# A change to a kernel

A Trainium2 kernel in raw Bass. Each change is traced through the code before it is run; then its result is given, and at the end why.

## The inputs

From the reference program:

~~~python
D_MODEL = 1024
BATCH = 1
SEQ = 128
DEPTH = 2
DEC_BATCH = 1
DEC_SEQ = 512
PAST_LEN = 128
GRID_W = 64
Q_BLOCK = 128
ROPE_BASE = 10000.0
NORM_EPS = 1e-6
HA = 4
DA = 64
HB = 4
NOPE = 64
ROPE_B = 32
VB = 128
Q_LORA = 192
KV_LORA = 128
HC = 8
NC = 64
W_LORA = 64
A_LORA = 64
G_LORA = 128
WKV_LN_EPS = 64e-5
WKV_DECAY_SCALE = 0.606531
HD = 8
PD = 64
G_SSM = 2
NS = 64
CHUNK = 128
D_INNER = HD * PD
CONV_CH = D_INNER + 2 * G_SSM * NS
F_FF = 2816
A_COLS = 3 * HA * 2 * DA
B_COLS = Q_LORA + KV_LORA + ROPE_B
C_COLS = 3 * HC * NC + 2 * W_LORA + 2 * A_LORA + G_LORA
D_COLS = D_INNER + CONV_CH + HD
MIX_WIDTH = HA * 2 * DA + HB * VB
kernel_name = 'hybrid_diffusion_trunk_step'
~~~

The reference program's inputs, by name, type and shape:

~~~text
x_prompt: float32 [1, 128, 1024]
x_sample: float32 [1, 512, 1024]
cache_l0_k: float32 [1, 4, 128, 128]
cache_l0_v: float32 [1, 4, 128, 128]
cache_l0_ckv: float32 [1, 128, 128]
cache_l0_kpe: float32 [1, 128, 32]
state_l1_wkv_fwd: float32 [1, 8, 64, 64]
state_l1_wkv_bwd: float32 [1, 8, 64, 64]
state_l1_ssm_fwd: float32 [1, 8, 64, 64]
state_l1_ssm_bwd: float32 [1, 8, 64, 64]
c: float32 [1, 1024]
c_ctx: float32 [1024]
ada_w_0: float32 [1024, 6144]
ada_b_0: float32 [6144]
norm1_0: float32 [1024]
norm2_0: float32 [1024]
ffn_up_0: float32 [1024, 5632]
ffn_conv_w_0: float32 [3, 5632]
ffn_conv_b_0: float32 [5632]
ffn_down_0: float32 [2816, 1024]
l0_w_in: float32 [1024, 1888]
l0_lambda_q1: float32 [64]
l0_lambda_k1: float32 [64]
l0_lambda_q2: float32 [64]
l0_lambda_k2: float32 [64]
l0_subln: float32 [128]
l0_q_norm: float32 [192]
l0_w_uq: float32 [192, 384]
l0_kv_norm: float32 [128]
l0_w_ukv: float32 [128, 768]
l0_w_out: float32 [1024, 1024]
ada_w_1: float32 [1024, 6144]
ada_b_1: float32 [6144]
norm1_1: float32 [1024]
norm2_1: float32 [1024]
ffn_up_1: float32 [1024, 5632]
ffn_conv_w_1: float32 [3, 5632]
ffn_conv_b_1: float32 [5632]
ffn_down_1: float32 [2816, 1024]
l1_w_in: float32 [1024, 3208]
l1_mu: float32 [1920]
l1_w0: float32 [2, 512]
l1_w2: float32 [2, 64, 512]
l1_a0: float32 [2, 512]
l1_a2: float32 [2, 64, 512]
l1_g2: float32 [128, 512]
l1_k_k: float32 [512]
l1_k_a: float32 [512]
l1_r_k: float32 [8, 64]
l1_ln_w: float32 [512]
l1_ln_b: float32 [512]
l1_conv_w: float32 [3, 768]
l1_conv_b: float32 [768]
l1_A_log: float32 [2, 8]
l1_dt_bias: float32 [2, 8]
l1_D: float32 [2, 8]
l1_gnorm: float32 [512]
l1_w_out: float32 [1024, 1024]
norm_f: float32 [1024]
~~~

## The kernel

This version passes the check below. Parts that the changes do not touch are left out, as marked.

~~~python
import math
from contextlib import ExitStack
import numpy as np
import concourse.bass as bass
from concourse import mybir
F32 = mybir.dt.float32
F32R = mybir.dt.float32r
ALU = mybir.AluOpType
ACT = mybir.ActivationFunctionType
AXX = mybir.AxisListType.X
P = 128
D = 1024
KT = D // P
NL, NP_, NPAST = 512, 128, 128
NT = NL + NP_
# ... lines 16 to 32 left out
def param_columns():
    at, n = {}, 0
    for name, w in ([("cond", 2 * KT)] +
# ... lines 36 to 43 left out
    return at, n
def const_columns():
    at, n = {}, 0
    for name, w in (("ident", P), ("blk", P), ("rotA", P), ("rotB", P), ("cosA", NL), ("sinA", NL),
                    ("cosB", NL), ("sinB", NL), ("gmask", 2 * P), ("wmask", 2 * P), ("wlev", 12 * 64),
                    ("id64", 64), ("reset65", 650), ("reset", NT), ("selh", 8 * P), ("selr", 4 * P)):
        at[name] = (n, w)
        n += w
    return at, n
def build(nc, t_in, t_out):
    PC, NPAR = param_columns()
    CC, NCON = const_columns()
    ctx = ExitStack()
    with ctx:
        def sb(name, n, dt=F32):
            return ctx.enter_context(nc.sbuf_tensor(name, [P, n], dt))
        def sem(name):
            return ctx.enter_context(nc.semaphore(name))
        ps_all = ctx.enter_context(nc.psum_tensor("ps", [P, 8 * 512], F32))
        def bank(b, n=512, p0=0, p1=P):
            return ps_all[p0:p1, 512 * b:512 * b + n]
        place = {}
        def placed(name, n):
            place[name] = -(-nc.sbuf_base // 32) * 32
            return sb(name, n)
        def rounded(name, over, at, n):
            return nc.alloc_sbuf_tensor_at(name, [P, n], F32R, offset=place[over] + 4 * at)
        ring = placed("ring", RING * SLOT)
        h_b = sb("h", KT * NT)
        merged_b = placed("merged", KT * NT)
        par = sb("par", NPAR)
        mods = sb("mods", 2 * 96)
        geff = sb("geff", 4 * 16)
        ones = sb("ones", P)
        ident = sb("ident", P)
        blk = sb("blk", P)
# ... lines 80 to 86 stand in the diff
            def take(n):
                a = work[:, pos[0]:pos[0] + n]
                pos[0] += n
                assert pos[0] <= WN, (pos[0], WN)
                return a
            return take
        take0 = area(0)
        hn_b = take0(KT * NT)
        W0 = KT * NT
        def tile(buf, t, a=0, b=NT, n=NT):
            return buf[:, t * n + a:t * n + b]
        h = lambda t, a=0, b=NT: tile(h_b, t, a, b)
        hn = lambda t, a=0, b=NT: tile(hn_b, t, a, b)
        merged = lambda t, a=0, b=NT: tile(merged_b, t, a, b)
        def pc(name, i=0, w=1, p0=0, p1=P):
            return par[p0:p1, PC[name] + i:PC[name] + i + w]
        blocks = []
        def kblock(src, c0, c1):
            return [(src[:, c0:c1].rearrange("(k p) c -> p k c", p=P), KT, 0, c1 - c0, c1 - c0)]
        IN_CUTS = [(c, c + 256) for c in range(1920, 2944, 256)] + [(2944, 3208)] + \
            [(c, min(c + 256, 1920)) for c in range(0, 1920, 256)]
        def plan():
            def ada(l, b):
                blocks.append(("ada", kblock(t_in[f"ada_w_{l}"], 512 * b, 512 * b + 512)))
            for l in range(2):
                if l == 0:
                    for b in range(ADA_FIRST):
                        ada(0, b)
                win = t_in[f"l{l}_w_in"]
                cuts = ((0, 512), (512, 1024), (1536, 1888), (1024, 1536)) if l == 0 else \
                    IN_CUTS
                for a, b in cuts:
                    blocks.append(("win", kblock(win, a, b)))
                if l == 0:
                    for n in range(ADA_FIRST, 24):
                        ada(n // 12, n % 12)
# ... lines 123 to 147 left out
        def sg(name):
            if name not in S:
                S[name] = sem(name)
            return S[name]
        phase = sem("phase_left")
        phase_no = [0, 0, 0, 0]
        def leave_phase(eng, who):
            phase_no[who] += 1
            eng.drain().then_inc(phase, 1)
            eng.wait_ge(phase, 4 * phase_no[who])
        PE_, ACT_, DVE_, POOL_ = range(4)
        class Chain:
            def __init__(self, eng, name):
                self.eng, self.sem, self.n = eng, sg(name), 0
            def __call__(self, ins):
                self.n += 1
                ins.then_inc(self.sem, 1)
                self.eng.wait_ge(self.sem, self.n)
        def mm(pe, out, lhsT, rhs, first=True, last=True):
            return pe.matmul(out, lhsT, rhs, start=first, stop=last)
        def project(pe, pair, lhs, rhs, nk, p1=P, toks=SEG, p0=0, before=None):
            for k in range(nk):
                if before is not None:
                    before(k)
                for a, b in toks:
                    ins = mm(pe, ps_all[p0:p1, 1024 * pair + a:1024 * pair + b], lhs(k), rhs(k, a, b),
                             k == 0, k == nk - 1)
            return ins
        def pair_ap(pair, a=0, b=NT, p0=0, p1=P):
            return ps_all[p0:p1, 1024 * pair + a:1024 * pair + b]
        def spair(pair, a=0, b=NT, p0=0, p1=P):
            o = 1024 * pair + 512 - NT // 2
            return ps_all[p0:p1, o + a:o + b]
        def project_split(pe, pair, wh, wl, xh, xl, nk, before=None, p1=P):
            for k in range(nk):
                if before is not None:
                    before(k)
                for w, x in ((wh, xh), (wh, xl), (wl, xh)):
                    for a, b in HALF:
                        ins = mm(pe, spair(pair, a, b, 0, p1), w(k), x(k, a, b), k == 0 and w is wh and x is xh,
                                 k == nk - 1 and w is wl)
# ... lines 189 to 195 stand in the diff
                ada_w[n] = next_block(pe)
# ... lines 197 to 204 stand in the diff
        def ada_turn(pe, n):
            pe.wait_ge(sg("ada_rowed"), n + 1)
# ... lines 207 to 217 stand in the diff
            dve.tensor_tensor(mods[:, 8 * n:8 * n + 8].rearrange("p (m c) -> p m c", c=2),
                              bank(ada_cols_bank(n), 8).rearrange("p (m c) -> p m c", c=2),
                              pc(f"ada_b{l}", 4 * b, 4).unsqueeze(2).to_broadcast([P, 4, 2]), ALU.add)\
                .then_inc(sg("ada_taken"), 1)
        def ada_gain(dve, l, i, ch):
            md = mods[:, 96 * l:96 * l + 96].rearrange("p (m c) -> p m c", c=2)
            g = geff[:, 16 * (2 * l + i):16 * (2 * l + i) + 16].rearrange("p (m c) -> p m c", c=2)
            ch(dve.tensor_scalar(g, md[:, 24 * i + 8:24 * i + 16, :], 1.0, None, ALU.add))
            ch(dve.tensor_tensor(g, g, pc(f"norm{i + 1}{l}", 0, KT).unsqueeze(2).to_broadcast([P, KT, 2]), ALU.mult))
        def mod(l, part, t, c):
            o = 96 * l + 2 * (8 * part + t) + c
            return mods[:, o:o + 1]
        def norm_square(act, n, t, base=None):
            if base is not None:
                act.wait_ge(sg("res_done"), base + t + 1)
            if t >= 2:
                act.wait_ge(sg("norm_sum"), 8 * n + t - 1)
            act.activation(tile(sqb, t % 2), h(t), ACT.Square).then_inc(sg("norm_sq"), 1)
        def norm_act(act, n, shift, nt=KT, split=False, meanwhile=None):
            act.wait_ge(sg("norm_sum"), 8 * n + 8)
            act.activation(stat[:, 0:NT], pair_ap(3), ACT.Sqrt, bias=small[:, 16:17], scale=1.0 / D)\
                .then_inc(sg("norm_root"), 1)
            if meanwhile is not None:
                meanwhile()
            if shift is not None:
                for t in range(nt):
                    act.wait_ge(sg("norm_scaled"), 8 * n + t + 1)
                    if split:
                        act.activation(xh(t, 0, NL), hn(t, 0, NL), ACT.Identity, bias=shift(t, 0))
                        act.activation(xh(t, NL, NT), hn(t, NL, NT), ACT.Identity, bias=shift(t, 1)).then_inc(sg("x_hi"), 1)
                        continue
                    act.activation(hn(t, 0, NL), hn(t, 0, NL), ACT.Identity, bias=shift(t, 0)).then_inc(sg("hn_half"), 1)
                    act.activation(hn(t, NL, NT), hn(t, NL, NT), ACT.Identity, bias=shift(t, 1)).then_inc(sg("hn_ready"), 1)
        def norm_sum(pe, n, t):
            pe.wait_ge(sg("norm_sq"), 8 * n + t + 1)
            for a, b in SEG:
                ins = mm(pe, pair_ap(3, a, b), ones[:, :], tile(sqb, t % 2, a, b), t == 0, t == KT - 1)
            ins.then_inc(sg("norm_sum"), 1)
        def norm_dve(dve, n, gain, ch, out=hn, shift=None, layer=0, meanwhile=None):
            dve.wait_ge(sg("norm_root"), n + 1)
            ch(dve.reciprocal(stat[:, NT:2 * NT], stat[:, 0:NT]))
            if meanwhile is not None:
                meanwhile()
            for t in range(KT):
                dve.scalar_tensor_tensor(out(t, 0, NL), h(t, 0, NL), gain(t, 0), stat[:, NT:NT + NL], ALU.mult, ALU.mult)
                dve.scalar_tensor_tensor(out(t, NL, NT), h(t, NL, NT), gain(t, 1), stat[:, NT + NL:2 * NT],
# ... lines 264 to 269 left out
        def norm_lo(dve, t, shift, layer):
            dve.wait_ge(sg("x_hi"), KT * layer + t + 1)
            for c, (a, b) in enumerate(SEG):
                ins = dve.scalar_tensor_tensor(xl(t, a, b), hn(t, a, b), shift(t, c), xh(t, a, b).bitcast(F32),
                                               ALU.add, ALU.subtract)
# ... lines 275 to 278 left out
        def residual_dve(dve, base, gate, ch, pair_ap=pair_ap, between=None):
            for m in range(KT):
# ... lines 281 to 283 left out
                dve.scalar_tensor_tensor(h(m, 0, NL), pair_ap(m % 2, 0, NL), gate(m, 0), h(m, 0, NL), ALU.mult, ALU.add)
                dve.scalar_tensor_tensor(h(m, NL, NT), pair_ap(m % 2, NL, NT), gate(m, 1), h(m, NL, NT),
                                         ALU.mult, ALU.add).then_inc(sg("res_done"), 1)
# ... lines 287 to 304 left out
        def conv3_dve(dve, acc, psrc, w0, w2, ch, final=None):
            for i, (a, b) in enumerate(SEG):
                ch(dve.scalar_tensor_tensor(acc(a + 1, b), psrc(a, b - 1), w0, acc(a + 1, b), ALU.mult, ALU.add))
            for i, (a, b) in enumerate(SEG):
                ins = dve.scalar_tensor_tensor(acc(a, b - 1), psrc(a + 1, b), w2, acc(a, b - 1), ALU.mult, ALU.add)
# ... lines 310 to 314 left out
        assert W0 + (FT + 4) * NT + 2 * SLOT <= WN
# ... lines 316 to 320 left out
        gh_conv, gh_stat = rounded("g_hi_conv", "work", W0 + FT * NT, 4 * NT), rounded("g_hi_stat", "stat", 0, 2 * NT)
# ... lines 322 to 385 left out
        def cw(l, tap, t):
            return pc(f"ffn_w{l}", tap * 2 * FT + t)
        def ffn_act(act, l):
            for m in range(FT):
                for half in range(2):
# ... lines 391 to 394 left out
                    act.activation(tile(cacc, 2 * (m % 2) + half), spair(n % 2), ACT.Identity,
                                   bias=pc(f"ffn_b{l}", half * FT + m), scale=cw(l, 1, half * FT + m))\
# ... lines 397 to 401 left out
                act.activation(a, a, ACT.Silu).then_inc(sg("gate_silu"), 1)
# ... lines 403 to 446 left out
        def stats_act(act, planned):
            i, c, items = planned
            for srcs, mat, scale, eps, outs in items:
# ... lines 450 to 457 left out
                act.activation(stat[:, (i % 2) * NT:(i % 2) * NT + NT], pair_ap(3), ACT.Sqrt,
                               bias=small[:, eps:eps + 1], scale=scale).then_inc(sg("st_root"), 1)
                i += 1
        def stats_pe(pe, planned):
            i, c, items = planned
            for srcs, mat, scale, eps, outs in items:
                if i >= 1:
                    pe.wait_ge(sg("st_root"), i)
                for j, (src, kk) in enumerate(srcs):
                    pe.wait_ge(sg("st_sq"), c + 1)
                    for a, b in SEG:
                        ins = mm(pe, pair_ap(3, a, b), mat[0:kk, :], sqb[0:kk, (c % 2) * NT + a:(c % 2) * NT + b],
# ... lines 470 to 473 left out
        def stats_dve(dve, planned, ch):
            i, c, items = planned
            for srcs, mat, scale, eps, outs in items:
                dve.wait_ge(sg("st_root"), i + 1)
                st = stat[:, (i % 2) * NT:(i % 2) * NT + NT]
                ch(dve.reciprocal(st, st))
# ... lines 480 to 489 left out
        pr_b, dT_b, dTp_b = tk(2 * 2 * NT), tk(2 * 5 * 512), tk(2 * P)
# ... lines 491 to 497 left out
        NEGLAM, SUB8 = 24, 25
        def rope(dve, x, x_raw, psum, cos, sin, ch, p0=0, p1=P, done=None):
            ch(dve.tensor_tensor(rt_b[p0:p1, :], psum, sin[p0:p1, :], ALU.mult))
            ch(dve.tensor_tensor(x, x, cos[p0:p1, :], ALU.mult))
            ins = dve.tensor_tensor(x, x, rt_b[p0:p1, :], ALU.add)
# ... lines 503 to 507 left out
        def mix0_pe(pe):
# ... lines 509 to 547 left out
            mm(pe, bank(6, 2), ones[0:64, :], small[0:64, 26:28]).then_inc(sg("lam_sum"), 1)
        low_norms = plan_stats([
            ([(tile(qd_b, 0), P), (qd_b[0:64, NT:2 * NT], 64)], ones, 1.0 / QL, 16,
             [(tile(qd_b, 0), tile(qd_b, 0), pc("q_norm", 0), P),
              (qd_b[0:64, NT:2 * NT], qd_b[0:64, NT:2 * NT], pc("q_norm", 1, 1, 0, 64), 64)]),
            ([(sqb[:, 0:NT] if False else merged(0), P)], ones, 1.0 / KVL, 16,
             [(merged(0), merged(0), pc("kv_norm"), P)])])
        def mix0_act(act):
            n = 0
            for m in range(8):
                act.wait_ge(sg("m0_prod"), n + 1)
                if m < 4:
                    act.activation(q(m), pair_ap(n % 3), ACT.Copy, scale=DA ** -0.5).then_inc(sg("m0_copied"), 1)
                else:
                    act.activation(kk_(m - 4, 0, NL), pair_ap(n % 3, 0, NL), ACT.Copy)
                    act.activation(kk_(m - 4, KP0, NK), pair_ap(n % 3, NL, NT), ACT.Copy).then_inc(sg("m0_copied"), 1)
                n += 1
            for i in range(4):
                act.wait_ge(sg("m0_prod"), n + 1)
                pp = n % 3
                if i == 0:
                    act.activation(tile(qd_b, 0), pair_ap(pp), ACT.Copy).then_inc(sg("m0_copied"), 1)
                elif i == 1:
                    act.activation(qd_b[0:64, NT:2 * NT], pair_ap(pp, 0, NT, 0, 64), ACT.Copy).then_inc(sg("m0_copied"), 1)
                elif i == 2:
                    act.activation(merged(0), pair_ap(pp), ACT.Copy).then_inc(sg("m0_copied"), 1)
                else:
                    act.activation(kpe_b[0:QK, 0:NL], pair_ap(pp, 0, NL, 0, QK), ACT.Copy)
                    act.activation(kpe_b[64:QK, KP0:NK], pair_ap(pp, NL, NT, 64, QK), ACT.Copy).then_inc(sg("m0_copied"), 1)
# ... lines 577 to 585 left out
            act.activation(small[:, 28:30], bank(6, 2), ACT.Exp).then_inc(sg("lam_exp"), 1)
        def mix0_dve(dve, ch):
# ... lines 588 to 601 left out
            dve.tensor_tensor(small[0:64, 26:28], lp[:, :, 0], lp[:, :, 1], ALU.mult).then_inc(sg("lam_prod"), 1)
            lam_init = 0.8 - 0.6 * math.exp(0.0)
            dve.wait_ge(sg("lam_exp"), 1)
            ch(dve.tensor_tensor(small[:, NEGLAM:NEGLAM + 1], small[:, 29:30], small[:, 28:29], ALU.subtract))
            ch(dve.tensor_scalar(small[:, NEGLAM:NEGLAM + 1], small[:, NEGLAM:NEGLAM + 1], -lam_init, None, ALU.add))
            ch(dve.tensor_scalar(small[:, SUB8:SUB8 + 1], pc("subln"), 1.0 - lam_init, None, ALU.mult))
        def att_units():
            return [(hd, qt) for hd in range(4) for qt in range(5)]
        def att_pe(pe, g):
            maps = 2 - g
            units = att_units()
            x = f"att{g}_"
            def scores(u):
                hd, qt = units[u]
                for s in range(maps):
                    i = maps * u + s
                    if i >= 2:
                        pe.wait_ge(sg(x + "exp"), i - 1)
# ... lines 620 to 622 left out
                    if qt < 4:
                        mm(pe, pair_ap(i % 2, 0, 512), lhs, key(0, 512))
                        ins = mm(pe, pair_ap(i % 2, 512, 640), lhs, key(512, 640))
                    else:
                        ins = mm(pe, pair_ap(i % 2, 0, P), lhs, key(KP0, NK))
                    ins.then_inc(sg(x + "scores"), 1)
            def transposes(u):
                hd, qt = units[u]
                pe.wait_ge(sg(x + "probs"), u + 1)
# ... lines 632 to 635 left out
                pb = pr_b[:, (u % 2) * 2 * NT:(u % 2) * 2 * NT + NT]
                for kt in range(5 if qt < 4 else 1):
                    ins = pe.transpose(bank(4)[:, P * kt:P * kt + P] if kt < 4 else bank(5, P), pb[:, P * kt:P * kt + P],
                                       ident[:, :])
# ... lines 640 to 650 left out
            for u in range(len(units) + 2):
                n = ADA_FIRST + 10 * g + u // 2
                if u % 2 == 0 and 2 <= u <= len(units):
                    ada_turn(pe, n - 1)
                if u < len(units):
                    scores(u)
                    ada_products(pe, n, range(4 * (u % 2), 4 * (u % 2) + 4))
                if 1 <= u <= len(units):
                    transposes(u - 1)
                if u >= 2 and units[u - 2][1] == 4:
                    values(units[u - 2][0])
        def att_act(act, g):
            maps = 2 - g
            units = att_units()
            x = f"att{g}_"
            for u in range(len(units) + 2):
                if u < len(units):
                    hd, qt = units[u]
                    w = NT if qt < 4 else P
                    for s in range(maps):
                        i = maps * u + s
                        act.wait_ge(sg(x + "max"), i + 1)
                        if u >= 2:
                            act.wait_ge(sg(x + "turned"), u - 1)
                        pb = pr_b[:, (u % 2) * 2 * NT + s * NT:(u % 2) * 2 * NT + s * NT + w]
                        c = 32 + (i % 4)
                        act.activation(pb, pair_ap(i % 2, 0, w), ACT.Exp, bias=small[:, c:c + 1],
                                       accum_out=small[:, c + 4:c + 5]).then_inc(sg(x + "exp"), 1)
                if 1 <= u <= len(units):
                    hd, qt = units[u - 1]
                    act.wait_ge(sg(x + "turned"), u)
                    if hd >= 2:
                        act.wait_ge(sg(x + "values"), hd - 1)
                    o = (hd % 2) * 2560
                    if qt < 4:
                        dst = dT_b[:, o:o + 2560].rearrange("p (k q) -> p k q", k=5)
                        act.activation(dst[:, 0:4, P * qt:P * qt + P], bank(4).rearrange("p (k q) -> p k q", k=4), ACT.Copy)
                        act.activation(dst[:, 4, P * qt:P * qt + P], bank(5, P), ACT.Copy).then_inc(sg(x + "turned_out"), 1)
                    else:
                        act.activation(dTp_b[:, (hd % 2) * P:(hd % 2) * P + P], bank(4, P), ACT.Copy)\
                            .then_inc(sg(x + "turned_out"), 1)
                if u >= 2 and units[u - 2][1] == 4:
                    hd = units[u - 2][0]
                    act.wait_ge(sg(x + "values"), hd + 1)
                    act.activation(merged(4 * g + hd, 0, NL), bank(6), ACT.Copy)
                    act.activation(merged(4 * g + hd, NL, NT), bank(5)[:, P:2 * P], ACT.Copy).then_inc(sg(x + "out"), 1)
        def att_dve(dve, g, ch):
# ... lines 698 to 731 stand in the diff
            for hd in range(4):
                if hd >= 2:
                    pe.wait_ge(sg("u0_copied"), hd - 1)
                for a, b in SEG:
                    mm(pe, pair_ap(hd % 2, a, b, 0, QK), wuq[:, QK * hd:QK * hd + QK], tile(qd_b, 0, a, b), True, False)
                    ins = mm(pe, pair_ap(hd % 2, a, b, 0, QK), wuq[0:64, 384 + QK * hd:384 + QK * hd + QK],
                             qd_b[0:64, NT + a:NT + b], False, True)
                ins.then_inc(sg("u0_prod"), 1)
            for hd in range(4):
                pe.wait_ge(sg("u0_copied"), hd + 3)
                for a, b in ((0, 512), (512, NK)):
                    ins = mm(pe, pair_ap(hd % 2, a, b, 0, 64), wukv[:, 192 * hd:192 * hd + 64], ckv_b[:, a:b])
                ins.then_inc(sg("u0_prod"), 1)
            for tt in range(6):
                pe.wait_ge(sg("u0_copied"), tt + 7)
                vcols = wukv[:, :].rearrange("p (h c) -> p h c", h=4)[:, :, 64:192]
                mm(pe, bank(2 * (tt % 2)), ckv_b[:, P * tt:P * tt + P], vcols).then_inc(sg("u0_prod"), 1)
            for hd in range(4):
                pe.wait_ge(sg("u0_copied"), 14)
                if hd >= 2:
                    pe.wait_ge(sg("u0_roped"), hd - 1)
                mm(pe, bank(4 + hd % 2, 512, 0, QK), rotB[0:QK, 0:QK], q_b[0:QK, NT * hd:NT * hd + NL]).then_inc(sg("u0_rot"), 1)
        def up0_act(act):
            for hd in range(4):
                act.wait_ge(sg("u0_prod"), hd + 1)
                act.activation(q_b[0:QK, NT * hd:NT * hd + NT], pair_ap(hd % 2, 0, NT, 0, QK), ACT.Copy,
                               scale=QK ** -0.5).then_inc(sg("u0_copied"), 1)
            for hd in range(4):
                act.wait_ge(sg("u0_prod"), hd + 5)
                act.activation(k_b[0:64, NK * hd:NK * hd + NK], pair_ap(hd % 2, 0, NK, 0, 64), ACT.Copy)\
                    .then_inc(sg("u0_copied"), 1)
            for tt in range(6):
                act.wait_ge(sg("u0_prod"), tt + 9)
                act.activation(v_b[:, 512 * tt:512 * tt + 512], bank(2 * (tt % 2)), ACT.Copy).then_inc(sg("u0_copied"), 1)
        def up0_pool(pool):
# ... lines 767 to 774 left out
        CB = WN - 15 * NT - 3 * 512
# ... lines 776 to 805 left out
        dt_raw, dt_sel = stat[0:8, 0:NT], stat[0:8, NT:NT + 104]
# ... lines 807 to 838 left out
        def p1_taps(n):
            _, _, i = p1_dst(n)
            if n < 10:
                return pc("conv_w", i), pc("conv_w", 6 + i), pc("conv_w", 12 + i), pc("conv_b", i)
            return (small[:, MUH + i:MUH + i + 1], small[:, MU1 + i:MU1 + i + 1], small[:, MUH + i:MUH + i + 1], 0.0)
# ... lines 844 to 850 left out
        def mix1_act(act):
            act.activation(small[0:40, EXPA:EXPA + 1], pc("A_log", 0, 1, 0, 40), ACT.Exp).then_inc(sg("exp_A"), 1)
            act.wait_ge(sg("mu_ready"), 1)
            for n in range(26):
# ... lines 855 to 864 left out
                if 13 <= n < 13 + len(SILU_N):
                    act.wait_ge(sg("p1_done"), 10)
                    buf, t, _ = p1_dst(SILU_N[n - 13])
                    act.activation(tile(buf, t), tile(buf, t), ACT.Silu).then_inc(sg("p1_silu"), 1)
# ... lines 869 to 871 left out
        spa, dA, cumA = sqb[:, 0:NT], sqb[:, NT:2 * NT], stat[:, 0:NT]
        def softplus_start_dve(dve):
            dve.scalar_tensor_tensor(spa[0:104, :], dq_b[0:104, :], -1.0, dq_b[0:104, :], ALU.mult, ALU.max).then_inc(sg("sp_abs"), 1)
        def decay_dve(dve, ch):
# ... lines 876 to 878 left out
            ch(dve.tensor_tensor(dq_b[0:104, :], dq_b[0:104, :], spa[0:104, :], ALU.add))
            dve.wait_ge(sg("exp_A"), 1)
            ch(dve.tensor_scalar(dA[0:40, :], dq_b[0:40, :], small[0:40, EXPA:EXPA + 1], -1.0, ALU.mult, ALU.mult))
            ch(dve.tensor_tensor_scan(cumA[0:40, :], c_reset[0:40, :], dA[0:40, :], 0.0, ALU.mult, ALU.add))
# ... lines 883 to 885 left out
            dve.tensor_tensor(c3(dq_b, 32, 40), c3(dq_b, 32, 40), c3(cumA, 32, 40)[:, :, P - 1:P].to_broadcast([8, 5, P]),
                              ALU.add).then_inc(sg("dq_ready"), 1)
        def mix1_dve(dve, ch):
            ch(dve.tensor_scalar(small[:, MUH:MUH + 15], pc("mu", 0, 15), 0.5, None, ALU.mult))
            ch(dve.tensor_scalar(small[:, KA1:KA1 + 4], pc("k_a", 0, 4), -1.0, 1.0, ALU.mult, ALU.add))
            ch(dve.tensor_tensor(small[:, DSUM:DSUM + 4], pc("Dskip", 0, 4), pc("Dskip", 4, 4), ALU.add))
            dve.tensor_scalar(small[:, MU1:MU1 + 15], pc("mu", 0, 15), -1.0, 1.0, ALU.mult, ALU.add).then_inc(sg("mu_ready"), 1)
            ch(dve.memset(dq_b[:, :], 0.0))
            ch(dve.memset(dt_sel, 0.0))
            for i in range(4):
                ch(dve.tensor_copy(dt_sel[:, 32 * i:32 * i + 8], ident[0:8, 0:8]))
            c = 0
            for n in range(26):
# ... lines 899 to 903 left out
                elif n == 10:
# ... lines 905 to 907 left out
                    for i in range(4):
                        ins = dve.tensor_scalar(dq_b[32 * i:32 * i + 8, :], spair(n % 3, 0, NT, 32 * i, 32 * i + 8),
                                                pc("dt_bias", 0, 1, 32 * i, 32 * i + 8), None, ALU.add)
# ... lines 911 to 937 left out
        def ssd_prep_dve(dve, ch):
            for t in range(4):
                ch(dve.tensor_scalar(merged(4 + t), tile(xs_b, t), small[:, DSUM + t:DSUM + t + 1], None, ALU.mult))
# ... lines 941 to 948 left out
        def ssd_prep_pe(pe):
            pe.wait_ge(sg("dq_ready"), 1)
            pe.wait_ge(sg("p1_silu"), 10)
            for c in range(5):
# ... lines 953 to 955 left out
                for t in range(4):
                    pe.transpose(bank(b0)[:, P * t:P * t + P], tile(xs_b, t, P * c, P * c + P), ident[:, :])
                pe.transpose(bank(b0 + 1)[:, 0:P], bc_b[:, P * c:P * c + P], ident[:, :])
                pe.transpose(bank(b0 + 1)[:, P:P + 104], dq_b[0:104, P * c:P * c + P], ident[0:104, 0:104])\
# ... lines 960 to 1013 left out
        def ssd_dve(dve, ch):
# ... lines 1015 to 1049 left out
            def back(u):
# ... lines 1051 to 1054 left out
                for g in range(2):
                    y3 = merged_b[:, (4 + 2 * g) * NT:(6 + 2 * g) * NT].rearrange("p (t n) -> p t n", n=NT)[:, :, P * c:P * c + P]
                    ch(dve.tensor_tensor(y3, y3, bank(5 + g, 256).rearrange("p (t n) -> p t n", n=P), ALU.add))
# ... lines 1058 to 1063 left out
                else:
                    dve.tensor_tensor(S3, S3, bank(7, 256).rearrange("p (r t) -> p r t", t=64), ALU.add)\
# ... lines 1066 to 1075 left out
        od_norm = plan_stats([([(merged(4 + t), P) for t in range(4)], ones, 1.0 / 512, 16,
                               [(merged(4 + t), merged(4 + t), pc("gnorm", t), P) for t in range(4)])])
# ... lines 1078 to 1089 left out
        en_b, agx_b, km_b = stat[:, 0:650], sqb[:, 0:NT], sqb[:, NT:2 * NT]
# ... lines 1091 to 1158 left out
        def wkv_pe(pe):
            for j in range(4):
# ... lines 1161 to 1163 left out
                for a, b in SEG:
                    ins = mm(pe, pair_ap(2 * (j % 2), a, b), blk[:, :], sqb[:, NT * (j % 2) + a:NT * (j % 2) + b])
                ins.then_inc(sg("wkv_ss"), 1)
            pe.wait_ge(sg("wkv_kk"), 4)
            for kind, n, i in wkv_order():
# ... lines 1169 to 1185 left out
                elif kind == "bktok":
                    banks = claim(pe, kind, n, i), claim(pe, kind, n, i, 1)
                    c0, c1 = HALF5[i]
                    for c in range(c0, c1):
                        for e in range(2):
                            p0, p1 = ROWS[e]
                            ins = pe.transpose(bank(banks[e])[:, 64 * (c - c0):64 * (c - c0) + 64], BK[p0:p1, c, e:e + 2, :],
                                               ident[p0:p1, p0:p1])
                    ins.then_inc(sg("wkv_bktok"), 1)
                elif kind == "vt":
                    to = claim(pe, kind, n, i)
                    for w in range(4 * i, min(4 * i + 4, 11)):
                        at = (8 + j) * NT + 64 * (w - 1)
                        ins = pe.transpose(bank(to)[:, P * (w - 4 * i):P * (w - 4 * i) + P], work[:, CB + at:CB + at + P], ident[:, :])
                    ins.then_inc(sg("wkv_vt"), 1)
                elif kind == "atok":
                    banks = claim(pe, kind, n, i), claim(pe, kind, n, i, 1)
                    c0, c1 = HALF5[i]
                    for c in range(c0, c1):
                        for e in range(2):
                            p0, p1 = ROWS[e]
                            at = 1344 * (n % 2) + 64 + P * c - 64 * e
                            ins = pe.transpose(bank(banks[e])[:, 64 * (c - c0):64 * (c - c0) + 64], AR_b[p0:p1, at:at + P],
                                               ident[p0:p1, p0:p1])
# ... lines 1210 to 1224 left out
                elif kind == "x0":
# ... lines 1226 to 1229 left out
                    for c in range(c0, c1):
                        for e in range(2):
                            p0, p1 = ROWS[e]
                            ins = mm(pe, bank(to)[p0:p1, 64 * (c - c0):64 * (c - c0) + 64], XT_(n)[p0:p1, c, :], ident[p0:p1, p0:p1])
# ... lines 1234 to 1322 left out
        def wkv_root_act(act, j):
# ... lines 1324 to 1326 left out
            act.activation(stat[:, NT * (j % 2):NT * (j % 2) + NT], pair_ap(2 * (j % 2)), ACT.Sqrt, bias=small[:, 17:18])\
# ... lines 1328 to 1390 left out
        def wkv_dve(dve, ch):
            for at, name in ((0, "w0"), (8, "a0")):
                ch(dve.tensor_scalar(hb_b[:, at:at + 8], pc(name, 0, 8), 0.5, None, ALU.mult))
            ch(dve.tensor_scalar(hb_b[:, 16:20], pc("k_a", 0, 4), 0.5, None, ALU.mult))
            ch(dve.tensor_scalar(hb_b[:, 20:24], pc("k_a", 0, 4), -0.5, 1.0, ALU.mult, ALU.add))
# ... lines 1396 to 1399 left out
            for j in range(4):
                dve.tensor_scalar(merged(j), k_(j), pc("k_k", j), None, ALU.mult).then_inc(sg("wkv_kx"), 1)
            for j in range(4):
                dve.wait_ge(sg("wkv_root"), j + 1)
                st = stat[:, NT * (j % 2):NT * (j % 2) + NT]
                ch(dve.reciprocal(st, st))
# ... lines 1406 to 1410 left out
            for kind, n, i in wkv_order():
# ... lines 1412 to 1415 left out
                if kind == "scan":
                    dve.wait_ge(sg("wkv_sw"), 2 * n + 2)
                    dve.tensor_tensor_scan(cum_b[:, :], c_reset2[:, :], swx_b[:, :], 0.0, ALU.mult, ALU.add)\
                        .then_inc(sg("wkv_scan"), 1)
                elif kind == "prod":
                    dve.wait_ge(sg("wkv_km"), n + 1)
                    ch(dve.scalar_tensor_tensor(agx_b[:, :], agx_b[:, :], 1.0, merged(j), ALU.add, ALU.mult))
# ... lines 1423 to 1446 left out
                elif kind == "xt":
                    lev, g = i
                    if lev < 5:
                        dve.wait_ge(sg("wkv_x"), 8 * n + 2 * (lev - 1) + g + 1)
                        x = X_(n)[:, 5 * g:5 * g + 5, :]
                        dve.tensor_tensor(x, x, VX(g), ALU.add).then_inc(sg("wkv_xu"), 1)
                    dve.wait_ge(sg("wkv_t"), 10 * n + 2 * (lev - 1) + g + 1)
                    x = XT_(n)[:, 5 * g:5 * g + 5, :]
                    dve.tensor_tensor(x, x, TT(g), ALU.add).then_inc(sg("wkv_tu"), 1)
                elif kind == "phi":
# ... lines 1457 to 1459 left out
                    dve.tensor_tensor(RP_[:, c0:c1, :], p[:, :, 0:64], AR(n)[:, c0:c1, 1, :], ALU.add)
                    done(dve.tensor_tensor(PH_[:, c0:c1, :], p[:, :, 64:128], many(c_id64[:, :], c1 - c0), ALU.add))
# ... lines 1462 to 1467 left out
                elif kind == "chain":
# ... lines 1469 to 1478 left out
                    else:
                        links += 1
                        dve.wait_ge(sg("wkv_link"), links)
                        dve.scalar_tensor_tensor(dst, bank(7, 64), pv(n, c), ZP_[:, c, :], ALU.mult, ALU.add)\
                            .then_inc(sg("wkv_s"), 1)
                elif kind == "y":
# ... lines 1485 to 1487 left out
                    done(dve.tensor_copy(to, bank(bank_of(kind, n, i), 320)) if d == 0 else
                         dve.tensor_tensor(to, to, bank(bank_of(kind, n, i), 320), ALU.add))
            dve.wait_ge(sg("wkv_s"), 10 * JOBS)
        def wkv_pool(pool):
            pl = Chain(pool, "pool_chain")
            pool.wait_ge(sg("wkv_loaded"), 16 * 5)
            for kind, n, i in wkv_order():
                j, d = n // 2, n % 2
                if kind == "lora":
                    pool.wait_ge(*evacuated("lora", n, i))
                    sw = sw65[:, 5 * i:5 * i + 5, 1:65]
                    pool.tensor_scalar(sw, sw, 1.0, None, ALU.add).then_inc(sg("wkv_sw"), 1)
                    pool.wait_ge(sg("wkv_sw"), 2 * n + i + 1)
                    if i == 1:
# ... lines 1502 to 1504 left out
                        pl(pool.tensor_scalar(km_b[:, :], agx_b[:, :], hb_b[:, 16 + j:17 + j], hb_b[:, 20 + j:21 + j], ALU.mult, ALU.add))
                        pool.tensor_tensor(km_b[:, :], km_b[:, :], k_(j), ALU.mult).then_inc(sg("wkv_km"), 1)
                        pool.wait_ge(sg("wkv_km"), n + 1)
                elif kind == "gram" and i == 2:
# ... lines 1509 to 1513 left out
                    pool.tensor_tensor(XT_(n), XT_(n), c_id64[:, :].unsqueeze(1).to_broadcast([P, NC, 64]), ALU.add)\
# ... lines 1515 to 1521 left out
        y_norms = [plan_stats([([(merged(j), P)], blk, 1.0 / 64, 18, [(merged(j), merged(j), pc("ln_w", j), P)])])
# ... lines 1523 to 1525 left out
        def post_pe(pe):
            for j in range(4):
                if j >= 3:
                    pe.wait_ge(sg("y_centred"), j - 2)
                for a, b in SEG:
                    ins = mm(pe, pair_ap(j % 3, a, b), blk[:, :], merged(j, a, b))
                ins.then_inc(sg("y_mean"), 1)
            pe.wait_ge(sg("y_centred"), 4)
            for j in range(4):
# ... lines 1535 to 1538 left out
                for a, b in SEG:
                    mm(pe, pair_ap(0, a, b), blk[:, :], bonus_b[j][:, a:b])
                    ins = mm(pe, pair_ap(1, a, b), g2s[:, P * j:P * j + P], low(2, a, b))
                ins.then_inc(sg("bonus"), 1)
                stats_pe(pe, y_norms[j])
        def post_act(act):
            act.wait_ge(sg("y_centred"), 4)
            for j in range(4):
                act.wait_ge(sg("bonus"), j + 1)
                act.activation(gates_b[j][:, :], pair_ap(1), ACT.Copy).then_inc(sg("gate_read"), 1)
                stats_act(act, y_norms[j])
        def post_dve(dve, ch):
            for j in range(4):
                dve.wait_ge(sg("y_mean"), j + 1)
                dve.scalar_tensor_tensor(merged(j), pair_ap(j % 3), -1.0 / 64, merged(j), ALU.mult, ALU.add)\
                    .then_inc(sg("y_centred"), 1)
            for j in range(4):
                dve.scalar_tensor_tensor(bonus_b[j][:, :], r_(j), pc("r_k", j), k_(j), ALU.mult, ALU.mult)\
                    .then_inc(sg("rk_ready"), 1)
            for j in range(4):
                dve.wait_ge(sg("bonus"), j + 1)
                dve.tensor_tensor(bonus_b[j][:, :], pair_ap(0), v_(j), ALU.mult).then_inc(sg("bonus_read"), 1)
                stats_dve(dve, y_norms[j], ch)
                dve.wait_ge(sg("bonus_read"), j + 1)
                ch(dve.scalar_tensor_tensor(merged(j), merged(j), pc("ln_b", j), bonus_b[j][:, :], ALU.add, ALU.add))
# ... lines 1564 to 1566 left out
        block = ctx.enter_context(nc.Block())
        @block.tensor
        def _(pe):
            pe.wait_ge(sg("cond_silu"), 1)
            ada_products(pe, 0, range(KT))
            for n in range(1, ADA_FIRST):
                ada_products(pe, n, range(KT))
                ada_turn(pe, n - 1)
            ada_turn(pe, ADA_FIRST - 1)
            for t in range(KT):
                norm_sum(pe, 0, t)
            mix0_pe(pe)
            leave_phase(pe, PE_)
            att_pe(pe, 0)
            stats_pe(pe, subln_norms)
            leave_phase(pe, PE_)
            up0_pe(pe)
            leave_phase(pe, PE_)
            att_pe(pe, 1)
            leave_phase(pe, PE_)
            wout_pe(pe, 0)
            ffn_pe(pe, 0)
            leave_phase(pe, PE_)
            mix1_pe(pe)
            leave_phase(pe, PE_)
            ssd_prep_pe(pe)
            ssd_pe(pe)
            pe.wait_ge(sg("od_gated"), 1)
            stats_pe(pe, od_norm)
            leave_phase(pe, PE_)
            wkv_pe(pe)
            leave_phase(pe, PE_)
            post_pe(pe)
            leave_phase(pe, PE_)
            wout_pe(pe, 16)
            ffn_pe(pe, 1)
# ... lines 1603 to 1610 stand in the diff
            norm_act(act, 0, lambda t, c: mod(0, 0, t, c))
            mix0_act(act)
            leave_phase(act, ACT_)
            att_act(act, 0)
            act.wait_ge(sg("att0_out"), 4)
            stats_act(act, subln_norms)
            leave_phase(act, ACT_)
            up0_act(act)
            leave_phase(act, ACT_)
            att_act(act, 1)
            leave_phase(act, ACT_)
            for t in range(KT):
                norm_square(act, 1, t, 0)
                if t == 3:
                    for part in range(WP):
                        w_hi_act(act, 0, 0, part, WP)
            norm_act(act, 1, lambda t, c: mod(0, 3, t, c), split=True)
            ffn_act(act, 0)
            leave_phase(act, ACT_)
            norm_act(act, 2, lambda t, c: mod(1, 0, t, c), split=True, meanwhile=lambda: in_hi(act, 0))
            mix1_act(act)
            leave_phase(act, ACT_)
            ssd_prep_act(act)
            ssd_act(act)
            act.wait_ge(sg("od_gated"), 1)
            stats_act(act, od_norm)
            leave_phase(act, ACT_)
            wkv_act(act)
            leave_phase(act, ACT_)
            post_act(act)
            leave_phase(act, ACT_)
            for t in range(KT):
                norm_square(act, 3, t, 16)
                if t == 3:
                    for part in range(WP):
                        w_hi_act(act, 1, 0, part, WP)
            norm_act(act, 3, lambda t, c: mod(1, 3, t, c), split=True)
            ffn_act(act, 1)
            norm_act(act, 4, None)
        @block.vector
        def _(dve):
# ... lines 1652 to 1660 stand in the diff
                ada_take_cols(dve, n - 1)
            ada_take_cols(dve, ADA_FIRST - 1)
            dve.wait_ge(sg("ada_taken"), ADA_FIRST)
            ada_gain(dve, 0, 0, ch)
            norm_dve(dve, 0, g_eff(0), ch)
            mix0_dve(dve, ch)
            leave_phase(dve, DVE_)
            att_dve(dve, 0, ch)
            stats_dve(dve, subln_norms, ch)
            leave_phase(dve, DVE_)
            up0_dve(dve, ch)
            leave_phase(dve, DVE_)
            att_dve(dve, 1, ch)
            dve.wait_ge(sg("ada_taken"), 24)
            for l, i in ((0, 1), (1, 0), (1, 1)):
                ada_gain(dve, l, i, ch)
            leave_phase(dve, DVE_)
            residual_dve(dve, 0, lambda t, c: mod(0, 2, t, c), ch,
                         between=lambda m: w_lo_dve(dve, 0, 0, m - 4, WP) if m >= 4 else None)
            norm_dve(dve, 1, g_eff(1), ch, shift=lambda t, c: mod(0, 3, t, c), layer=0)
            ffn_dve(dve, 0, ch)
            leave_phase(dve, DVE_)
            norm_dve(dve, 2, g_eff(2), ch, shift=lambda t, c: mod(1, 0, t, c), layer=1, meanwhile=lambda: in_lo(dve, 0))
            mix1_dve(dve, ch)
            leave_phase(dve, DVE_)
            ssd_prep_dve(dve, ch)
            ssd_dve(dve, ch)
            stats_dve(dve, od_norm, ch)
            leave_phase(dve, DVE_)
            wkv_dve(dve, ch)
            leave_phase(dve, DVE_)
            post_dve(dve, ch)
            leave_phase(dve, DVE_)
            residual_dve(dve, 16, lambda t, c: mod(1, 2, t, c), ch,
                         between=lambda m: w_lo_dve(dve, 1, 0, m - 4, WP) if m >= 4 else None)
            norm_dve(dve, 3, g_eff(3), ch, shift=lambda t, c: mod(1, 3, t, c), layer=2)
            ffn_dve(dve, 1, ch)
            norm_dve(dve, 4, lambda t, c: pc("norm_f", t), ch)
        outs = [0]
        @block.gpsimd
        def _(pool):
# ... lines 1702 to 1707 left out
            pool.dma_start(ident[:, :], cs("ident")).then_inc(sg("x_loaded"), 16)
# ... lines 1709 to 1720 left out
            pool.dma_start(rt_b[:, 0:P], cs("ident")).then_inc(sg("m0_loaded"), 16)
            pool.dma_start(rt_b[:, P:2 * P], cs("ident")).then_inc(sg("m0_loaded"), 16)
# ... lines 1723 to 1771 left out
def shape_constants():
# ... lines 1773 to 1779 left out
    put("ident", np.eye(P))
# ... lines 1781 to 1824 left out
def lay_out(inp):
# ... lines 1826 to 1830 left out
    put("cond", np.stack([pack_columns(f["c"][0]), pack_columns(f["c_ctx"])], 2).reshape(P, 16))
# ... lines 1832 to 1849 left out
    small = np.zeros((P, 2), np.float32)
    for base, d in ((0, 0), (32, 1), (64, 0), (96, 1)):
        small[base:base + 8, 0] = f["l1_dt_bias"][d]
    for base, d in ((0, 0), (32, 1)):
        small[base:base + 8, 1] = f["l1_A_log"][d]
    put("dt_bias", small)
# ... lines 1856 to 1889 left out
~~~

## The check

Each version is built for the chip and then run in the instruction-level simulator with its race detector on. The run must end, and the outputs must be finite and agree with the reference within bounds. A version can fail by a data race, a semaphore race, a deadlock, NaN or inf, wrong values, a read of memory that it has not written, or a refusal by the build. The simulator fills memory that was never written with NaN and refuses most reads of bytes that still belong to an earlier tile.

## Change 1, to the kernel above

~~~diff
--- before.py
+++ after.py
@@ -80,7 +80,8 @@
         stat = placed("stat", 2 * NT)
         sqb = sb("sqb", 2 * NT)
         small = sb("small", 160)
-        WN = 30800
+        cond_b = sb("cond", KT * 32)
+        WN = 30544
         work = placed("work", WN)
         def area(start):
             pos = [start]
@@ -189,7 +190,9 @@
             return ins
         ada_rows_bank = lambda n: 7 if n >= ADA_FIRST else 6 + n % 2
         ada_cols_bank = lambda n: 7 if n >= ADA_FIRST else 5
-        ada_row = lambda n: stat[0:2, 512 * (n % 2):512 * (n % 2) + 512]
+        ada_row = lambda n: stat[:, 512 * (n % 2):512 * (n % 2) + 512]
+        cond = cond_b[:, :].rearrange("p (k c) -> p k c", k=KT)
+        group_sum = small[:, 104:106]
         ada_w = {}
         def ada_products(pe, n, ks):
             if ks[0] == 0:
@@ -197,8 +200,8 @@
                 if n >= ADA_FIRST:
                     pe.wait_ge(sg("ada_taken"), n)
             for k in ks:
-                ins = mm(pe, bank(ada_rows_bank(n), 512, 0, 2), small[:, 2 * k:2 * k + 2], ada_w[n][:, k, :],
-                         k == 0, k == KT - 1)
+                p0 = 32 * (k % 4)
+                ins = mm(pe, bank(ada_rows_bank(n), 512, p0, p0 + 32), cond[:, k, :], ada_w[n][:, k, :], k < 4, k >= 4)
             if ks[-1] == KT - 1:
                 ins.then_inc(sg("ada_rows"), 1)
                 released.append((sg("ada_rows"), n + 1))
@@ -207,11 +210,11 @@
             if n >= 1:
                 pe.wait_ge(sg("ada_taken"), n)
             for m in range(4):
-                ins = mm(pe, bank(ada_cols_bank(n))[:, 2 * m:2 * m + 2], ada_row(n)[:, P * m:P * m + P], ident[0:2, 0:2])
+                ins = mm(pe, bank(ada_cols_bank(n))[:, 2 * m:2 * m + 2], ada_row(n)[:, P * m:P * m + P], group_sum)
             ins.then_inc(sg("ada_cols"), 1)
         def ada_take_rows(dve, n):
             dve.wait_ge(sg("ada_rows"), n + 1)
-            dve.tensor_copy(ada_row(n), bank(ada_rows_bank(n), 512, 0, 2)).then_inc(sg("ada_rowed"), 1)
+            dve.tensor_copy(ada_row(n), bank(ada_rows_bank(n))).then_inc(sg("ada_rowed"), 1)
         def ada_take_cols(dve, n):
             l, b = n // 12, n % 12
             dve.wait_ge(sg("ada_cols"), n + 1)
@@ -698,34 +701,39 @@
             maps = 2 - g
             units = att_units()
             x = f"att{g}_"
+            def largest(u, s):
+                i = maps * u + s
+                w = NT if units[u][1] < 4 else P
+                dve.wait_ge(sg(x + "scores"), i + 1)
+                c = 32 + (i % 4)
+                dve.tensor_reduce(small[:, c:c + 1], pair_ap(i % 2, 0, w), AXX, ALU.max, negate=True)\
+                    .then_inc(sg(x + "max"), 1)
+            def mix(v):
+                w = NT if units[v][1] < 4 else P
+                dve.wait_ge(sg(x + "exp"), maps * v + maps)
+                pb = pr_b[:, (v % 2) * 2 * NT:(v % 2) * 2 * NT + w]
+                c = 36 + (maps * v) % 4
+                ch(dve.reciprocal(small[:, c + 4:c + 4 + maps], small[:, c:c + maps]))
+                if g == 0:
+                    pb2 = pr_b[:, (v % 2) * 2 * NT + NT:(v % 2) * 2 * NT + NT + w]
+                    ch(dve.tensor_tensor(small[:, c + 5:c + 6], small[:, c + 5:c + 6], small[:, NEGLAM:NEGLAM + 1], ALU.mult))
+                    ch(dve.tensor_scalar(pb, pb, small[:, c + 4:c + 5], None, ALU.mult))
+                    dve.scalar_tensor_tensor(pb, pb2, small[:, c + 5:c + 6], pb, ALU.mult, ALU.add)\
+                        .then_inc(sg(x + "probs"), 1)
+                else:
+                    dve.tensor_scalar(pb, pb, small[:, c + 4:c + 5], None, ALU.mult).then_inc(sg(x + "probs"), 1)
             for u in range(len(units) + 1):
                 n = ADA_FIRST + 10 * g + u // 2
+                if u < len(units):
+                    largest(u, 0)
+                if u >= 1:
+                    mix(u - 1)
                 if u % 2 == 0 and u >= 2:
                     ada_take_rows(dve, n - 1)
+                if u < len(units) and maps == 2:
+                    largest(u, 1)
+                if u % 2 == 0 and u >= 2:
                     ada_take_cols(dve, n - 1)
-                if u < len(units):
-                    w = NT if units[u][1] < 4 else P
-                    for s in range(maps):
-                        i = maps * u + s
-                        dve.wait_ge(sg(x + "scores"), i + 1)
-                        c = 32 + (i % 4)
-                        dve.tensor_reduce(small[:, c:c + 1], pair_ap(i % 2, 0, w), AXX, ALU.max, negate=True)\
-                            .then_inc(sg(x + "max"), 1)
-                if u >= 1:
-                    v = u - 1
-                    w = NT if units[v][1] < 4 else P
-                    dve.wait_ge(sg(x + "exp"), maps * v + maps)
-                    pb = pr_b[:, (v % 2) * 2 * NT:(v % 2) * 2 * NT + w]
-                    c = 36 + (maps * v) % 4
-                    ch(dve.reciprocal(small[:, c + 4:c + 4 + maps], small[:, c:c + maps]))
-                    if g == 0:
-                        pb2 = pr_b[:, (v % 2) * 2 * NT + NT:(v % 2) * 2 * NT + NT + w]
-                        ch(dve.tensor_tensor(small[:, c + 5:c + 6], small[:, c + 5:c + 6], small[:, NEGLAM:NEGLAM + 1], ALU.mult))
-                        ch(dve.tensor_scalar(pb, pb, small[:, c + 4:c + 5], None, ALU.mult))
-                        dve.scalar_tensor_tensor(pb, pb2, small[:, c + 5:c + 6], pb, ALU.mult, ALU.add)\
-                            .then_inc(sg(x + "probs"), 1)
-                    else:
-                        dve.tensor_scalar(pb, pb, small[:, c + 4:c + 5], None, ALU.mult).then_inc(sg(x + "probs"), 1)
         subln_norms = plan_stats([
             ([(merged(t), P)], ones, 1.0 / P, 16, [(merged(t), merged(t), small[:, SUB8:SUB8 + 1], P)]) for t in range(4)])
         def up0_pe(pe):
@@ -1603,8 +1611,9 @@
         @block.scalar
         def _(act):
             act.wait_ge(sg("par_loaded"), 16)
-            act.activation(small[:, 0:16], pc("cond", 0, 16), ACT.Silu).then_inc(sg("cond_silu"), 1)
             act.wait_ge(sg("eps_ready"), 1)
+            act.activation(cond[:, :, 0:2], pc("cond", 0, 16).rearrange("p (k c) -> p k c", c=2), ACT.Silu)\
+                .then_inc(sg("cond_silu"), 1)
             act.wait_ge(sg("x_loaded"), 16 * 4)
             for t in range(KT):
                 norm_square(act, 0, t)
@@ -1652,9 +1661,13 @@
             ch = Chain(dve, "vector_chain")
             for col, val in ((16, EPS), (17, 1e-12), (18, 64e-5), (19, 1.0)):
                 ch(dve.memset(small[:, col:col + 1], val))
+            ch(dve.memset(cond_b[:, :], 0.0))
             dve.memset(ones[:, :], 1.0).then_inc(sg("eps_ready"), 1)
             dve.wait_ge(sg("par_loaded"), 16)
             dve.wait_ge(sg("x_loaded"), 16 * 4)
+            ch(dve.tensor_tensor(group_sum, ident[:, 0:2], ident[:, 32:34], ALU.add))
+            for g in (64, 96):
+                ch(dve.tensor_tensor(group_sum, group_sum, ident[:, g:g + 2], ALU.add))
             ada_take_rows(dve, 0)
             for n in range(1, ADA_FIRST):
                 ada_take_rows(dve, n)
~~~

### Trace

1. The diff in order.
 - Hunk 1: new SBUF buffer `cond_b`, 8*32 = 256 columns; `WN` goes from 30800 to 30544.
 - Hunk 2: `ada_row` widens from 2 to 128 partitions of `stat`; `cond` is a view of `cond_b`; `group_sum` is `small[:, 104:106]`.
 - Hunk 3: the ada products use `cond[:, k, :]` (128 by 32) and go to partitions 32*(k%4) of banks 6 or 7, with start for k<4 and stop for k>=4.
 - Hunk 4: the column turn contracts over 128 partitions against `group_sum`; the row copy covers 128 partitions.
 - Hunk 5: `att_dve` is reordered: `largest(u, 0)`, `mix(u-1)`, take rows, `largest(u, 1)`, take cols.
 - Hunk 6: Silu writes `cond`, after `eps_ready`.
 - Hunk 7: DVE zeroes `cond_b` and builds `group_sum` from `ident`.

2. Space. 256 columns are added and 256 removed, so the SBUF total stays the same. Does the smaller `work` break an assert? One that is printed is `W0 + (FT + 4) * NT + 2 * SLOT <= WN`. With W0 = 5120, FT = 2816/128 = 22 and a slot holding 8*512 = 4096, it gives 5120 + 16640 + 8192 = 29952, below 30544. SLOT itself and most `take` calls are left out. `CB = WN - 15 * NT - 3 * 512` moves down by 256 to 19408, and its lower neighbours are left out too. Nothing printed refuses.

3. Start of `cond`. DVE runs `ch(dve.memset(cond_b[:, :], 0.0))`, which waits for its own completion, and only then the ones memset that increments `eps_ready`. ACT waits `eps_ready` >= 1, writes `cond[:, :, 0:2]` and increments `cond_silu`. PE waits on that before product 0. The source view (p, 8, 2) matches the destination (p, 8, 2). Both writes are ordered and columns 2 to 31 are zero.

4. Products, n = 0, bank 6. k=0 writes partitions 0-31 with start, k=1 32-63, k=2 64-95, k=3 96-127; k=4 accumulates onto 0-31, up to k=7 on 96-127. Can one start clear another group's bits? The Trainium skill's PSUM page gives the zero region as the bank times the quadrants written, and each output is exactly one quadrant, so the four groups stay separate. Output starts at 0/32/64/96 are legal column tiles. `ada_rows` rides on k=7, and the TensorE page says matmuls complete in program order, so all four quadrants are in place when DVE reads `bank(ada_rows_bank(n))`.

5. Turn. `group_sum[p, c]` = ident[p, c] + ident[p, 32+c] + ident[p, 64+c] + ident[p, 96+c], which is 1 where p mod 32 = c. The other rows of `ada_row` hold finite zeros. The matmul takes lhsT (128 by 128) and rhs (128 by 2), out 128 by 2, summing the four groups: the sum over all eight k. DVE builds `group_sum` by chained adds after `x_loaded` reaches 64, which covers `ident`, and before `ada_take_rows(dve, 0)`, whose increment PE awaits. Whether columns 104 and 105 of `small` have another user cannot be fully told from the printed lines; the attention uses 32 to 43.

6. Wider `stat`, prologue. ACT's first write of `stat` in `norm_act` waits `norm_sum` >= 8. PE issues those sums after `ada_turn(pe, ADA_FIRST - 1)`, so the last turn's read of `stat` has finished. For n=2, bank 6 is reused only after `ada_turn(pe, 0)` waited for `ada_rowed` >= 1. Ordered.

7. The attention reorder, with waits by hand, g = 0, maps = 2, F = ADA_FIRST. On entry `ada_rowed` = F and `ada_taken` = F.
 - PE u=0: no turn; `scores(0)` brings `att0_scores` to 2; products F, k 0..3.
 - DVE u=0: `largest(0, 0)` waits scores >= 1, then `largest(0, 1)` waits >= 2. `att0_max` = 2.
 - PE u=1: `scores(1)` waits `att0_exp` >= 1 and 2, which ACT supplies after the maxima; scores = 4. Products F, k 4..7, `ada_rows` = F+1. `transposes(0)` waits `att0_probs` >= 1.
 - DVE u=1: `largest(1, 0)` waits 3; `mix(0)` waits exp >= 2, probs = 1; `largest(1, 1)` waits 4. No ada work. PE's transposes pass.

8. u=2, n = F+1. PE's loop, unchanged and printed, begins with:
`if u % 2 == 0 and 2 <= u <= len(units): ada_turn(pe, n - 1)`
before `scores(u)`. `ada_turn(pe, F)` executes `pe.wait_ge(sg("ada_rowed"), n + 1)`, that is `ada_rowed` >= F+1. Does DVE supply it in time? Its u=2 now begins with `largest(2, 0)`: i = 4, `dve.wait_ge(sg(x + "scores"), i + 1)` asks for scores >= 5. `ada_take_rows(dve, F)`, the only source of `ada_rowed` = F+1, stands after `largest(2, 0)` and `mix(1)`.

9. Can scores reach 5 otherwise? The only increment of `att0_scores` is `ins.then_inc(sg(x + "scores"), 1)` inside `scores(u)`: two per unit, so 4 after u=0 and u=1. The fifth belongs to `scores(2)`, behind PE's blocked turn. PE waits for DVE's row copy and DVE waits for PE's score product. The old order took rows and columns before any maximum of unit u, so PE's turn was fed first; the move removed exactly that property.

10. Could the semaphore already be at F+1? `ada_take_rows` runs for 0 to F-1 in the prologue, F increments, and the diff adds no extra call. Left-out lines in `att_pe` sit inside `scores`, `transposes` and `values`; the unit loop itself is printed whole. ACT cannot help: at u=2 it waits `att0_max` >= 5, which needs the same `largest(2, 0)`.

11. Remaining hazard in the reorder: `ada_take_cols` after `largest(u, 1)` would also hang on its own terms only if PE needed `ada_taken` before its scores; `ada_products(n)` waits `ada_taken` >= n after `scores(u)`, so that placement would have been sound. `mix(u-1)` waits exp of unit u-1, whose maxima were issued in the previous trip, also sound. The fault is confined to the row copy's place.

12. Weighing. The cond layout, quadrant groups and group sum trace correctly, and the smaller `work` is a modest unseen risk for a build assert. The circular wait at unit 2 of the first attention does not depend on timing: PE at `ada_rowed` >= F+1, DVE at `att0_scores` >= 5. No earlier printed access is unordered. The forecast is a hang there.

Verdict before the run: it deadlocks (chance of passing: 3 in 100).

### Result

The version deadlocked.

~~~text
DeadlockException: Deadlock detected!
simulate(): machine quiescent with 21 timeline(s) still parked — deadlock:
  core 0 I-15016: parked on SemWait { wait: SyncWait { sync_type: semaphore, id: 206, ant_name: Some("att0_max"), wait_mode: sem_ge_imm, wait_value: Some(5), wait_reg: None }, receive_overhead_ns: 4 }
  core 0 I-16980: parked on SemWait { wait: SyncWait { sync_type: semaphore, id: 121, ant_name: Some("att0_scores"), wait_mode: sem_ge_imm, wait_value: Some(5), wait_reg: None }, receive_overhead_ns: 7 }
  core 0 I-20555: parked on SemWait { wait: SyncWait { sync_type: semaphore, id: 102, ant_name: Some("phase_left"), wait_mode: sem_ge_imm, wait_value: Some(8), wait_reg: None }, receive_overhead_ns: 35 }
[cut]
~~~

## Trying a fix

Steps 8 and 9 found it: `att0_scores` >= 5 is the vector engine's wait in `largest(2, 0)`, `att0_max` >= 5 ACT's behind it; the list is cut. The scores must precede `ada_turn`; moving the turn, not the row copy, keeps the new vector order.

~~~diff
--- before.py
+++ after.py
@@ -654,8 +654,9 @@
             for u in range(len(units) + 2):
                 n = ADA_FIRST + 10 * g + u // 2
+                if u < len(units):
+                    scores(u)
                 if u % 2 == 0 and 2 <= u <= len(units):
                     ada_turn(pe, n - 1)
                 if u < len(units):
-                    scores(u)
                     ada_products(pe, n, range(4 * (u % 2), 4 * (u % 2) + 4))
                 if 1 <= u <= len(units):
~~~

`scores(2)` needs only `att0_exp` up to 4, from maxima of trip 1, so `largest(2, 0)`, `mix(1)` and the row copy follow, and the turn passes. The columns are taken before `ada_products` reuses bank 7. With one map the order holds too, and trip 20 has no scores to wait for. The run never got past this point, so a later clash over `small[:, 104:106]` or the smaller `work` could still show; a pass is likelier. Chance of passing: 88 in 100.

The patched version failed with a data race.

~~~text
PsumBankConflict: PSUM bank conflict (core 0): PE WRITE(ps) and the earlier DVE READ(ps) both use PSUM bank 7, partitions 0-31, and nothing orders them: the earlier instruction is DVE instruction #214 and engine PE is only synchronized with DVE instructions through #213. Two engines may not access one 2048-byte PSUM bank within the same 32-partition quadrant at the same time, reads included and whether or not their bytes overlap (here partitions 0-127 on DVE and 0-127 on PE): the bank is one single-ported RAM per partition and the hardware does not arbitrate. On trn2 the NEFF runs to completion and NRT reports TRAINIUM_NC_ERROR_TYPE_PSUM_COLLISION (NRT_EXEC_COMPLETED_WITH_ERR, code 1004), a colliding read can return corrupted data and a colliding Activation or DVE write is mostly dropped; measured for every pairing of a PE write, an Activation read or write and a DVE read or write in one block, clean across quadrants and across banks. Order the two with a semaphore wait, or put them on different banks. (neuron-cc's scheduler fences such pairs, in a pass concourse does not run; Tile s
~~~

### A second try, on top of the first

The deadlock is gone; it hid a race in the diff's own reorder. The message, cut at its end, has PE write bank 7 on partitions 0-127 against DVE's read #214, with PE synchronized through #213. The printed order likely makes #213 the last row copy of the first attention, for which `ada_turn` waits, and #214 the add in `ada_take_cols(dve, n - 1)` at u = 20. The writer is then `stats_pe(pe, subln_norms)`: `pair_ap(3)` spans banks 6 and 7, and no `leave_phase` stands before it. Before the diff `mix(19)` followed the column read, so `att0_probs` ordered it; now nothing does. PE must wait for that `ada_taken`, ADA_FIRST + 10, before the sums. After the second attention `leave_phase` already orders the same read.

~~~diff
--- before.py
+++ after.py
@@ -1588,4 +1588,5 @@
             leave_phase(pe, PE_)
             att_pe(pe, 0)
+            pe.wait_ge(sg("ada_taken"), ADA_FIRST + 10)
             stats_pe(pe, subln_norms)
             leave_phase(pe, PE_)
~~~

Ten column reads fall in the first attention, at u = 2 to 20, so `ada_taken` reaches ADA_FIRST + 10. The last needs only a turn that PE has already issued, so the wait ends. ACT's reads of `pair_ap(3)` follow PE's sums and are ordered too. Remaining risk: the identification of #214 rests on the printed order, and later phases have not run with the smaller `work` or columns 104 and 105 of `small`. A pass is likely. Chance of passing: 90 in 100.

The patched version passed the check.

With both edits the check passes, so the cycle is gone and the columns are read before the sums write; the patched version was not run on a chip. It cures both faults and keeps the new vector order. It gives up the turn's place ahead of the scores, and the sums' freedom to start before the last column read, an order they need. "The scores must precede `ada_turn`" is too strong: a row copy ahead of `largest(u, 0)` would also break the cycle. "PE must wait for that `ada_taken`" is too strong as well: a column read moved back ahead of `mix(19)`, with its row copy still before it, would again be covered by `att0_probs`. The numbers #213 and #214 cannot be counted from the printed lines, but the pass bears out "likely": the added wait covers no vector instruction after that column read, and `ada_turn` had already covered the row copy just before it.

## Why change 1 failed

Two rules decide the case. The first comes from the order of the engines' loops: what one engine awaits before a product must not stand, in the other engine's program, behind a wait for that product.

The second comes from the PSUM rule that accesses of two engines to one bank and quadrant need an order. A wait for an increment on a compute instruction covers that engine's compute work before it, and nothing later on that engine. With the column read moved behind the last `mix`, neither that trip's row count nor its `att0_probs` covers it. In earlier trips the next `ada_products` waits for `ada_taken`; after the last trip of the first attention the sums come before any further product, so they need an order of their own.

A chip would hang on the first fault as well: the Trainium skill's page on debugging hangs names an unsatisfiable set of semaphore waits as a usual cause. Not run on one.

The trace in hindsight. Steps 8 and 9 decided the first run and hold; step 10's prediction of ACT's wait matches the message. Step 11 is false in two places. It calls the late column copy sound, having looked for a hang and at `ada_products(n)` alone: on the last trip of the first attention no product follows, and the read was left unordered against the sums. So the fault was not "confined to the row copy's place".

The pass also settles the doubts of steps 2 and 5 for the simulator: the smaller `work` builds, and columns 104 and 105 of `small` give no wrong values. Steps 2, 5 and 10 leaned on left-out lines. Step 6's trip at n = 2 needs `ADA_FIRST` above 2; `ada_taken` reaching 24 after two groups of 10 gives 4.

To carry over. When a consumer loop is reordered so that one engine waits for new products before it performs a side task, read the other engine's loop body in order and check that it does not wait for that side task before issuing those products, starting with the first trip where the side task occurs. Then check the last trip: a read moved behind a signal loses the order that signal gave it, and with no next trip its order before the next access has to come from elsewhere, for instance from another wait, or the read stays ahead of the signal.
